# A change to a kernel

A Trainium2 kernel in Tile. Each change is traced through the code before it is run; then its result is given, and at the end why.

## The inputs

From the reference program:

~~~python
D_MODEL = 1024
BATCH = 1
SEQ = 1024
DEPTH = 2
DEC_BATCH = 8
DEC_SEQ = 1
PAST_LEN = 8192
PAGE_SIZE = 128
N_MIXERS = 2
N_CONV_LAYERS = (DEPTH + 1) // 2
N_RWKV_LAYERS = DEPTH // 2
N_META = 16
CONV_WIDTH = 31
CONV_BUF = CONV_WIDTH - 1
HEAD_SIZE = 64
N_HEADS = D_MODEL // HEAD_SIZE
D_FF = 4 * D_MODEL
DECAY_LORA = 64
AAA_LORA = 64
GATE_LORA = 128
RMS_EPS = 1e-6
LN_EPS = 1e-5
GN_EPS = 64e-5
L2_EPS = 1e-12
kernel_name = "hybrid_conformer_conv_rwkv7_step"
_drawn_inputs = setup_inputs
def setup_inputs(seed: int = 0) -> dict:
    key = jax.random.key(seed)
    ks = iter(jax.random.split(key, 64))
    D = D_MODEL
    NC = N_CONV_LAYERS
    NR = N_RWKV_LAYERS
    def nrm(shape, scale):
        return jax.random.normal(next(ks), shape, jnp.float32) * scale
    def uni(shape, lo, hi):
        return jax.random.uniform(next(ks), shape, jnp.float32, lo, hi)
    return {
        "x_prompt": nrm((BATCH, SEQ, D), 1.0),
        "x_sample": nrm((DEC_BATCH, DEC_SEQ, D), 1.0),
        "state_conv": nrm((NC, DEC_BATCH, CONV_BUF, D), 0.5),
        "state_shift": nrm((NR, DEC_BATCH, D), 1.0),
        "state_wkv": nrm((NR, DEC_BATCH, N_HEADS, HEAD_SIZE, HEAD_SIZE), 0.3),
        "meta_tokens": nrm((N_META, D), 1.0),
        "norm_mix": 1.0 + nrm((DEPTH, D), 0.05),
        "norm_mlp": 1.0 + nrm((DEPTH, D), 0.05),
        "norm_final": 1.0 + nrm((D,), 0.05),
        "conv_w_pw1": nrm((NC, D, 2 * D), D ** -0.5),
        "conv_b_pw1": nrm((NC, 2 * D), 0.02),
        "conv_w_dw": nrm((NC, CONV_WIDTH, D), CONV_WIDTH ** -0.5),
        "conv_b_dw": nrm((NC, D), 0.02),
        "conv_ln_g": 1.0 + nrm((NC, D), 0.05),
        "conv_ln_b": nrm((NC, D), 0.02),
        "conv_w_pw2": nrm((NC, D, D), D ** -0.5),
        "conv_b_pw2": nrm((NC, D), 0.02),
        "rwkv_x_mix": uni((NR, 6, D), 0.0, 1.0),
        "rwkv_w_r": nrm((NR, D, D), D ** -0.5),
        "rwkv_w_k": nrm((NR, D, D), D ** -0.5),
        "rwkv_w_v": nrm((NR, D, D), D ** -0.5),
        "rwkv_w_o": nrm((NR, D, D), D ** -0.5),
        "rwkv_w0": uni((NR, D), -3.0, 1.0),
        "rwkv_w1": nrm((NR, D, DECAY_LORA), 0.5 * D ** -0.5),
        "rwkv_w2": nrm((NR, DECAY_LORA, D), 0.5 * DECAY_LORA ** -0.5),
        "rwkv_a0": nrm((NR, D), 0.1),
        "rwkv_a1": nrm((NR, D, AAA_LORA), 0.5 * D ** -0.5),
        "rwkv_a2": nrm((NR, AAA_LORA, D), 0.5 * AAA_LORA ** -0.5),
        "rwkv_g1": nrm((NR, D, GATE_LORA), D ** -0.5),
        "rwkv_g2": nrm((NR, GATE_LORA, D), GATE_LORA ** -0.5),
        "rwkv_k_k": 0.85 + nrm((NR, D), 0.05),
        "rwkv_k_a": 1.0 + nrm((NR, D), 0.05),
        "rwkv_r_k": nrm((NR, N_HEADS, HEAD_SIZE), 0.1),
        "rwkv_gn_g": 1.0 + nrm((NR, D), 0.05),
        "rwkv_gn_b": nrm((NR, D), 0.02),
        "w_mlp_in": nrm((DEPTH, D, D_FF), D ** -0.5),
        "w_mlp_out": nrm((DEPTH, D_FF, D), D_FF ** -0.5),
    }
def setup_inputs(seed=0):
    import zlib
    import numpy as np
    out = dict(_drawn_inputs(seed))
    spreads = {}
    factors = {'conv_b_pw1': 2.681, 'conv_ln_b': 3.063, 'rwkv_gn_g': 3.55, 'rwkv_gn_b': 8.0}
    for name, (base, spread) in spreads.items():
        noise = np.random.default_rng([zlib.crc32(name.encode()), seed]).standard_normal(out[name].shape)
        drawn = base * np.exp(spread * noise) if base else spread * noise
        out[name] = __import__('jax').numpy.asarray(drawn.astype(out[name].dtype))
    for name, factor in factors.items():
        out[name] = (out[name] * factor).astype(out[name].dtype)
    return out
~~~

## The kernel

This version passes the check below. Parts that the changes do not touch are left out, as marked.

~~~python
from contextlib import ExitStack
from itertools import chain
import concourse.bass as bass
import concourse.tile as tile
from concourse import mybir
from concourse.masks import make_identity
F32 = mybir.dt.float32
F32R = mybir.dt.float32r
BF16 = mybir.dt.bfloat16
AF = mybir.ActivationFunctionType
ALU = mybir.AluOpType
AX = mybir.AxisListType
PSUM = bass.MemoryType.PSUM
P = 128
D = 1024
KT = D // P
DFF = 4096
META = 16
SEQ = 1024
DEC = 8
NP_TOK = META + SEQ
T = NP_TOK + DEC
CW = 31
CB = CW - 1
HS = 64
NCH = 1 + SEQ // HS
# ... lines 27 to 30 left out
CHUNKS = [(1, 4), (5, 4), (9, 4), (13, 4)]
N2 = 344
G2 = [(16, 344), (360, 344), (704, 344)]
DECAY_SCALE = 0.6065306597126334
RMS_EPS = 1e-6
LN_EPS = 1e-5
GN_EPS = 64e-5
L2_EPS = 1e-12
HALF = [slice(0, HS), slice(HS, P)]
def hybrid_step(tc, x_prompt, x_sample, state_conv, state_shift, state_wkv, meta_tokens,
# ... lines 41 to 50 left out
    with ctx:
        def pool(stack, name, bufs, **kw):
            return stack.enter_context(tc.tile_pool(name=name, bufs=bufs, reuse_waits="tile", **kw))
        consts = pool(ctx, "consts", 1)
        ident = consts.tile([P, P], F32, name="ident")
        make_identity(nc, ident)
        ones_d = consts.tile([P, P], F32, name="ones_d")
        nc.vector.memset(ones_d, 1.0 / D)
        eps_t = consts.tile([P, 4], F32, name="eps_t")
# ... lines 60 to 62 left out
        d_x2 = dram.tile([P, KT, G0[2][1]], F32, name="d_x2")
        d_h = dram.tile([P, KT, T], F32, name="d_h")
        d_ar = dram.tile([NCH, P, KT, 2 * HS], F32, name="d_ar")
        d_bk = dram.tile([NCH, P, KT, 2 * HS], F32, name="d_bk")
        d_v = dram.tile([NCH, P, KT, HS], F32, name="d_v")
        d_bv = dram.tile([P, KT, T], F32, name="d_bv")
        d_g = dram.tile([P, KT, T], F32, name="d_g")
        d_y = dram.tile([P, KT, T], F32, name="d_y")
        d_z = dram.tile([P, KT, T], F32, name="d_z")
        d_n = dram.tile([NCH, KT, P, 16], F32, name="d_n")
        d_p = dram.tile([NCH, KT, P, 16], F32, name="d_p")
        d_dec = dram.tile([6, DEC, D], F32, name="d_dec")
        d_yd = dram.tile([DEC, D], F32, name="d_yd")
# ... lines 76 to 100 left out
        pvec = consts.tile([P, ntile * P], F32, name="pvec")
        wdw = consts.tile([P, KT, CW], F32, name="wdw")
        def vec(name, i):
            c = col[name] + i
            return pvec[:, c:c + 1]
        cur = {}
        def open_tmp(stack, nmax, tag, bufs=3, **kw):
            cur["n"] = nmax
            cur["tmp"] = pool(stack, f"tmp{tag}", bufs, **kw)
            cur["stat"] = pool(stack, f"stat{tag}", 1, **kw)
        def stat(name, tag, bufs, w=None):
            return cur["stat"].tile([P, w or cur["n"]], F32, name=name, tag=tag, bufs=bufs)
        def open_weights(stack, raw_bufs, bufs, tag):
            cur["raw"] = pool(stack, f"wraw{tag}", raw_bufs)
            cur["wsp"] = pool(stack, f"wsp{tag}", 1)
            cur["bufs"] = bufs
        def split(hi, lo, src, eng_lo):
            nc.scalar.copy(hi, src)
            eng_lo.tensor_sub(lo, src, hi.bitcast(F32))
        def load_w(src, shape, name, eng_lo, tag="w"):
            a, b = shape
            raw = cur["raw"].tile([P, 8 * P], F32, name=f"{name}_raw", tag="raw")
            nc.sync.dma_start(raw[:, :a * b].rearrange("p (a b) -> p a b", a=a), src)
            nb = cur["bufs"][tag]
            hi = cur["wsp"].tile([P, 8 * P], F32R, name=f"{name}_hi", tag=tag + "h", bufs=nb)
            lo = cur["wsp"].tile([P, 8 * P], F32R, name=f"{name}_lo", tag=tag + "l", bufs=nb)
            split(hi[:, :a * b], lo[:, :a * b], raw[:, :a * b], eng_lo)
            v = lambda t: t[:, :a * b].rearrange("p (a b) -> p a b", a=a)
            return v(hi), v(lo)
        def load_col(w, m, name, eng_lo, tag="w"):
            return load_w(w[:, m * P:(m + 1) * P].rearrange("(k p) c -> p k c", p=P), (KT, P), name, eng_lo, tag)
        def mm3(ps, w, act, first, last):
            nc.tensor.matmul(ps, w[0], act[0], start=first, stop=False)
            nc.tensor.matmul(ps, w[1], act[0], start=False, stop=False)
            nc.tensor.matmul(ps, w[0], act[1], start=False, stop=last)
        def bank(name, tag="mm"):
            return cur[tag].tile([P, 512], F32, name=name, tag=tag)
        def dense(w, act, n, name):
            ps = bank(f"ps_{name}")
            for k in range(KT):
                mm3(ps[:, :n], (w[0][:, k, :], w[1][:, k, :]), (act[0][:, k, :n], act[1][:, k, :n]), k == 0, k == KT - 1)
            return ps
        def new_act(pl, name, nmax, tag="act"):
            return (pl.tile([P, KT, nmax], F32R, name=f"{name}_h", tag=f"{tag}h"),
                    pl.tile([P, KT, nmax], F32R, name=f"{name}_l", tag=f"{tag}l"))
        def tt(name, tag):
            return cur["tmp"].tile([P, cur["n"]], F32, name=name, tag=tag)
        def mean_bcast(src, n, name, square):
# ... lines 149 to 161 left out
            return ps
        def rstd_of(ps, n, eps_i, name, tag="rs", bufs=2):
            sd = stat(f"sd_{name}", "sd", 1)
            nc.scalar.activation(sd[:, :n], ps[:, :n], AF.Sqrt, bias=eps_t[:, eps_i:eps_i + 1])
            rs = stat(f"rs_{name}", tag, bufs)
            nc.vector.reciprocal(rs[:, :n], sd[:, :n])
            return rs
        def mlp_in(pl, hv, n, layer, name):
            ah, al = new_act(pl, name, cur["n"])
            for k in range(KT):
                g = vec("norm_mlp", layer * KT + k)
                nc.scalar.activation(ah[:, k, :n], hv[:, k, :], AF.Copy, scale=g)
                nc.vector.scalar_tensor_tensor(al[:, k, :n], hv[:, k, :], g, ah[:, k, :n].bitcast(F32),
                                               op0=ALU.mult, op1=ALU.subtract)
            rs = rstd_of(mean_bcast(hv, n, name, True), n, 0, name, "rsm", 2)
            return ah, al, rs
        def mlp(layer, groups, hid_pool, lag, eng_w, eng_h, fill=None):
            w_in, w_out = w_mlp_in[layer], w_mlp_out[layer]
            nj = DFF // P
            hid = {}
            def inp(j):
                w = load_col(w_in, j, f"wi{layer}_{groups[0][0]}_{j}", eng_w, "wi")
                for gn, hv, n, ah, al, rs in groups:
                    if j % 2 == 0:
                        hid[gn, j // 2] = [hid_pool.tile([P, 2, cur["n"]], F32R, name=f"h{q}{layer}{gn}_{j}", tag=f"h{q}") for q in "hl"]
                    hh, hl = hid[gn, j // 2]
                    ps = dense(w, (ah, al), n, f"in{layer}_{j}_{gn}")
                    r = tt(f"r{layer}_{j}_{gn}", "t1")
                    nc.vector.scalar_tensor_tensor(r[:, :n], ps[:, :n], 0.0, rs[:, :n], op0=ALU.max, op1=ALU.mult)
                    s = tt(f"s{layer}_{j}_{gn}", "t2")
                    nc.scalar.activation(s[:, :n], r[:, :n], AF.Square)
                    split(hh[:, j % 2, :n], hl[:, j % 2, :n], s[:, :n], eng_h)
            def out(b):
                w = [load_w(w_out[j * P:(j + 1) * P, :].rearrange("p (k c) -> p k c", c=P), (KT, P),
                            f"wo{layer}_{groups[0][0]}_{j}", eng_w, "wo") for j in (2 * b, 2 * b + 1)]
                for gn, hv, n, ah, al, rs in groups:
                    hh, hl = hid.pop((gn, b))
                    for m in range(KT):
                        ps = bank(f"out{layer}_{b}_{gn}_{m}")
                        for i in range(2):
                            mm3(ps[:, :n], (w[i][0][:, m, :], w[i][1][:, m, :]), (hh[:, i, :n], hl[:, i, :n]), i == 0, i == 1)
                        nc.vector.tensor_add(hv[:, m, :], hv[:, m, :], ps[:, :n])
            for j in range(nj):
                inp(j)
                b, last = divmod(j - lag, 2)
                if b >= 0 and last:
                    out(b)
                if fill:
                    fill()
            for b in range((nj - 1 - lag + 1) // 2, nj // 2):
                out(b)
        with ExitStack() as l0:
            cur["mm"] = pool(l0, "psum0", 4, space=PSUM)
            cur["x"] = pool(l0, "psx0", 2, space=PSUM)
            psc = pool(l0, "psc", 2, space=PSUM)
            with ExitStack() as s:
                pl = pool(s, "pload", 1)
                stg = [pl.tile([P, P], F32, name=f"stg{i}") for i in range(ntile)]
# ... lines 220 to 224 left out
                wst = pl.tile([CW, D], F32, name="wst")
                nc.scalar.dma_start(wst, conv_w_dw.rearrange("l w c -> (l w) c"))
                for i, t in enumerate(stg):
                    pt = bank("ptp")
                    nc.tensor.transpose(pt[:, :P], t, ident)
                    nc.vector.tensor_copy(pvec[:, i * P:(i + 1) * P], pt[:, :P])
                pt = bank("ptw")
                for k in range(KT):
                    nc.tensor.transpose(pt[:, k * CW:(k + 1) * CW], wst[:, k * P:(k + 1) * P], ident[:CW, :CW])
                nc.vector.tensor_copy(wdw, pt[:, :KT * CW].rearrange("p (k w) -> p k w", k=KT))
            open_tmp(l0, N0, "0")
            residp = pool(l0, "resid0", 2)
            open_weights(l0, 3, {"wi": 3, "wo": 3}, 0)
            upool = pool(l0, "upool", 1)
            actp = pool(l0, "actp0", 2)
            u = [upool.tile([P, KT, CB + N0], F32, name=f"u{g}") for g in range(3)]
            udec = upool.tile([P, KT, DEC], F32, name="udec")
            nc.gpsimd.memset(u[0][:, :, :CB], 0.0)
            h = {}
            def prompt_of(g):
                return min(G0[g][0] + G0[g][1], NP_TOK) - G0[g][0]
            def segments(g):
                c0, n = G0[g]
                out = []
                for c in range(0, n, P):
# ... lines 250 to 252 left out
                    if a < META:
                        parts.append((0, meta_tokens[a:META, :]))
                    lo, hi = max(a, META), min(b, NP_TOK)
                    if hi > lo:
                        parts.append((lo - a, x_prompt[0, lo - META:hi - META, :]))
                    if b > NP_TOK:
                        parts.append((NP_TOK - a, x_sample.rearrange("b t d -> (b t) d")))
                    out.append((c, w, parts))
                return out
            def load_x(pl, g):
                tiles = []
                for i, (c, w, parts) in enumerate(segments(g)):
                    xt = pl.tile([P, D], F32, name=f"xt{g}_{i}", tag="xt")
                    for r0, src in parts:
                        nc.sync.dma_start(xt[r0:r0 + src.shape[0], :], src)
                    junk = pl.tile([P, D], BF16, name=f"xj{g}_{i}", tag="xj", bufs=1)
# ... lines 269 to 273 left out
                return tiles
            def transpose_x(g, tiles, ah, al):
                n = G0[g][1]
                for k in range(KT):
                    ps = bank(f"tx{g}_{k}")
                    for c, w, xt, ss in tiles:
                        nc.tensor.transpose(ps[:, c:c + w], xt[:w, k * P:(k + 1) * P], ident[:w, :w])
                    if g < 2:
                        nc.vector.tensor_copy(h[g][:, k, :n], ps[:, :n])
                    else:
                        t = tt(f"xs{k}", "t1")
                        nc.vector.tensor_copy(t[:, :n], ps[:, :n])
                        nc.sync.dma_start(d_x2[:, k, :], t[:, :n])
                for c, w, xt, ss in tiles:
                    nc.vector.tensor_scalar(xt[:w, :], xt[:w, :], ss[:w, 2:3], None, op0=ALU.mult)
                for k in range(KT):
                    ps = bank(f"tn{g}_{k}")
                    for c, w, xt, ss in tiles:
                        nc.tensor.transpose(ps[:, c:c + w], xt[:w, k * P:(k + 1) * P], ident[:w, :w])
                    gk = vec("norm_mix", k)
                    nc.scalar.activation(ah[:, k, :n], ps[:, :n], AF.Copy, scale=gk)
                    nc.vector.scalar_tensor_tensor(al[:, k, :n], ps[:, :n], gk, ah[:, k, :n].bitcast(F32),
                                                   op0=ALU.mult, op1=ALU.subtract)
            def pw1(g, act):
                n, npr = G0[g][1], prompt_of(g)
                for m in range(KT):
                    wg = load_col(conv_w_pw1[0], KT + m, f"pg{g}_{m}", nc.gpsimd, "wo")
                    wa = load_col(conv_w_pw1[0], m, f"pa{g}_{m}", nc.gpsimd, "wi")
                    pg = dense(wg, act, n, f"g{g}_{m}")
                    sg = tt(f"sg{g}_{m}", "t1")
                    nc.scalar.activation(sg[:, :n], pg[:, :n], AF.Sigmoid, bias=vec("b_pw1", KT + m))
                    pa = dense(wa, act, n, f"a{g}_{m}")
                    nc.vector.scalar_tensor_tensor(u[g][:, m, CB:CB + npr], pa[:, :npr], vec("b_pw1", m),
                                                   sg[:, :npr], op0=ALU.add, op1=ALU.mult)
                    if g < 2:
                        nc.gpsimd.tensor_copy(u[g + 1][:, m, :CB], u[g][:, m, npr:npr + CB])
                    else:
                        nc.vector.scalar_tensor_tensor(udec[:, m, :], pa[:, npr:n], vec("b_pw1", m),
                                                       sg[:, npr:n], op0=ALU.add, op1=ALU.mult)
            def conv(g):
                n, ug = prompt_of(g), u[g]
                for m in range(KT):
                    acc = psc.tile([P, 512], F32, name=f"cv{g}_{m}", tag="cv")
                    nc.vector.tensor_scalar(acc[:, :n], ug[:, m, 0:n], wdw[:, m, 0:1], vec("b_dw", m),
                                            op0=ALU.mult, op1=ALU.add)
                    for j in range(1, CW):
                        nc.vector.scalar_tensor_tensor(acc[:, :n], ug[:, m, j:j + n], wdw[:, m, j:j + 1],
                                                       acc[:, :n], op0=ALU.mult, op1=ALU.add)
                    nc.scalar.copy(ug[:, m, CB:CB + n], acc[:, :n])
            def conv_dec(c, c_col):
                with ExitStack() as s:
                    dp = pool(s, "decw", 1)
                    sd = [cur["raw"].tile([P, D], F32, name=f"sdec{i}", tag="raw")[:4 * CB, :] for i in range(2)]
                    for i in range(2):
                        nc.scalar.dma_start(sd[i], state_conv[0, 4 * i:4 * i + 4].rearrange("b w d -> (b w) d"))
                        for b in range(4):
                            nc.scalar.dma_start(o_conv_sample[0, 4 * i + b, 0:CB - 1, :], sd[i][b * CB + 1:(b + 1) * CB, :])
                    for m in range(KT):
                        win = dp.tile([P, DEC, CW], F32, name=f"win{m}", tag="win", bufs=2)
                        ps = bank(f"pw{m}", "x")
                        for i in range(2):
                            nc.tensor.transpose(ps[:, i * 4 * CB:(i + 1) * 4 * CB], sd[i][:, m * P:(m + 1) * P],
                                                ident[:4 * CB, :4 * CB])
                        nc.scalar.copy(win[:, :, :CB], ps[:, :DEC * CB].rearrange("p (b w) -> p b w", b=DEC))
                        nc.gpsimd.tensor_copy(win[:, :, CB:CW], udec[:, m, :].unsqueeze(2))
                        nc.vector.tensor_mul(win, win, wdw[:, m:m + 1, :].broadcast_to([P, DEC, CW]))
                        rd = dp.tile([P, DEC], F32, name=f"rd{m}", tag="rd", bufs=2)
                        nc.vector.tensor_reduce(rd, win, axis=AX.X, op=ALU.add)
                        nc.scalar.activation(c[:, m, c_col:c_col + DEC], rd, AF.Identity, bias=vec("b_dw", m))
            def conv_states():
                st = cur["raw"].tile([P, D], F32, name="cst", tag="raw")
                sdn = cur["raw"].tile([P, D], F32, name="csd", tag="raw")
                last = prompt_of(2)
                for half in range(2):
                    ps = bank(f"pcs{half}", "x")
                    pd = bank(f"pcd{half}", "x")
                    for q in range(4):
                        m = half * 4 + q
                        nc.tensor.transpose(ps[:CB, q * P:(q + 1) * P], u[2][:, m, last:last + CB], ident)
                        nc.tensor.transpose(pd[:DEC, q * P:(q + 1) * P], udec[:, m, :], ident)
                    nc.scalar.copy(st[:CB, half * 512:(half + 1) * 512], ps[:CB, :])
                    nc.scalar.copy(sdn[:DEC, half * 512:(half + 1) * 512], pd[:DEC, :])
                nc.scalar.dma_start(o_conv_prompt[0, 0], st[:CB, :])
                nc.scalar.dma_start(o_conv_sample[0, :, CB - 1, :], sdn[:DEC, :])
            def ln_silu(g):
# ... lines 359 to 361 left out
                for k in range(KT):
                    nc.vector.tensor_sub(c[:, k, :n], c[:, k, :n], mu[:, :n])
                rs = rstd_of(mean_bcast(c, n, f"va{g}", True), n, 1, f"ln{g}")
                ah, al = new_act(actp, f"ln{g}", N0)
                for k in range(KT):
                    t = tt(f"ln{g}_{k}", "t2")
                    nc.vector.tensor_mul(t[:, :n], c[:, k, :n], rs[:, :n])
                    s = tt(f"sl{g}_{k}", "t1")
                    nc.scalar.activation(s[:, :n], t[:, :n], AF.Silu, scale=vec("ln_g", k), bias=vec("ln_b", k))
                    split(ah[:, k, :n], al[:, k, :n], s[:, :n], nc.gpsimd)
                return ah, al
            def pw2(g, act):
                n = G0[g][1]
                for m in range(KT):
                    w = load_col(conv_w_pw2[0], m, f"p2{g}_{m}", nc.gpsimd, "wi")
                    ps = dense(w, act, n, f"o{g}_{m}")
                    nc.vector.scalar_tensor_tensor(h[g][:, m, :n], ps[:, :n], vec("b_pw2", m), h[g][:, m, :n],
                                                   op0=ALU.add, op1=ALU.add)
            def post(g):
                c0, n = G0[g]
                if g == 2:
                    h[g] = residp.tile([P, KT, N0], F32, name=f"h0_{g}", tag="h")
                    nc.sync.dma_start(h[g][:, :, :n], d_x2)
                pw2(g, ln_silu(g))
                hv = h[g][:, :, :n]
                ah, al, rs = mlp_in(actp, hv, n, 0, f"m0{g}")
                mlp(0, [(str(g), hv, n, ah, al, rs)], hidp, 1, nc.gpsimd, nc.vector)
                for k in range(KT):
                    nc.sync.dma_start(d_h[:, k, c0:c0 + n], hv[:, k, :])
            with ExitStack() as s:
                xin = pool(s, "xin", 3)
                for g in range(3):
                    if g < 2:
                        h[g] = residp.tile([P, KT, N0], F32, name=f"h0_{g}", tag="h")
                    tl = load_x(xin, g)
                    act = new_act(actp, f"hn{g}", N0)
                    transpose_x(g, tl, *act)
                    pw1(g, act)
            hidp = pool(l0, "hidp0", 2)
            conv(0)
            post(0)
            conv(1)
            post(1)
            conv_states()
            conv(2)
            conv_dec(u[2][:, :, CB:], prompt_of(2))
            post(2)
        lm = ctx.enter_context(ExitStack())
        masks = pool(lm, "masks", 1)
        m_ar = masks.tile([P, 2 * HS], F32, name="m_ar")
        nc.gpsimd.memset(m_ar, 1.0)
        for i, op in enumerate((ALU.is_gt, ALU.is_ge)):
            v = m_ar[:HS, i * HS:(i + 1) * HS]
            nc.gpsimd.affine_select(out=v, in_=v, compare_op=op, fill=0.0, base=0, pattern=[[1, HS]], channel_multiplier=-1)
        nc.sync.dma_start(m_ar[HS:, :], m_ar[:HS, :])
        def block_ind(w, name, view):
            nb = P // w
            t = masks.tile([P, nb], F32, name=name)
            nc.gpsimd.memset(t, 1.0)
            nc.gpsimd.affine_select(out=t, in_=t, compare_op=ALU.is_ge, fill=0.0, base=0, pattern=[[-w, nb]], channel_multiplier=1)
            nc.gpsimd.affine_select(out=t, in_=t, compare_op=ALU.is_ge, fill=0.0, base=w - 1, pattern=[[w, nb]], channel_multiplier=-1)
            v = view(t)
            q = masks.tile([P, v.shape[1]], F32, name=name + "q")
            nc.vector.tensor_reduce(q, v, axis=AX.X, op=ALU.add)
            return q
# ... lines 427 to 429 left out
        m_off = masks.tile([P, 32], F32, name="m_off")
        nc.gpsimd.memset(m_off, 0.0)
        nc.vector.tensor_copy(m_off[:, :16], par16[:, 1:2].broadcast_to([P, 16]))
        ident2 = masks.tile([P, HS], F32, name="ident2")
        nc.gpsimd.tensor_copy(ident2, ident[:, :HS])
        nc.gpsimd.tensor_add(ident2, ident2, ident[:, HS:])
        hsum = masks.tile([P, P], F32, name="hsum")
        hmean = masks.tile([P, P], F32, name="hmean")
        nc.vector.memset(hsum, 0.0)
        nc.vector.memset(hmean, 0.0)
        for sl in HALF:
            nc.vector.memset(hsum[sl, sl], 1.0)
            nc.vector.memset(hmean[sl, sl], 1.0 / HS)
        cur["mm"] = pool(lm, "psum1", 3, space=PSUM)
        cur["x"] = pool(lm, "psx1", 2, space=PSUM)
        cur["w"] = pool(lm, "psw", 3, space=PSUM)
        lw = ctx.enter_context(ExitStack())
        wk = pool(lw, "wk", 1, side="right")
        ld = ctx.enter_context(ExitStack())
        open_tmp(ld, N1, "1", 3, side="right")
        PB = [32 * (p // 2) + 2 * (p % 2) for p in range(KT)]
        hsel = masks.tile([P, PB[-1] + P], F32, name="hsel")
        nc.vector.memset(hsel, 0.0)
        for q in range(2):
            nc.vector.memset(hsel[HALF[q], PB[-1] + q:PB[-1] + q + 1], 1.0)
        head_sel = lambda p: hsel[:, PB[-1] - PB[p]:PB[-1] - PB[p] + P]
        hspread = masks.tile([P, 2, P], F32, name="hspread")
        for o in range(2):
            hs = tt(f"hs{o}", "t1")
            nc.vector.memset(hs[:, :P], 0.0)
            for q in range(2):
                nc.vector.memset(hs[HALF[q], :P].rearrange("p (i r) -> p i r", r=32)[:, :, 2 * o + q:2 * o + q + 1], 1.0)
            pt = bank(f"pth{o}", "x")
            nc.tensor.transpose(pt[:, :P], hs[:, :P], ident)
            nc.scalar.copy(hspread[:, o, :], pt[:, :P])
        def spread(ps, r, p):
            rows = slice(32 * (p // 2), 32 * (p // 2) + 32)
            nc.tensor.matmul(ps, hspread[rows, p % 2, :], r[rows], start=True, stop=True, tile_position=(rows.start, 0))
        half = masks.tile([P, 2 * KT], F32, name="half")
# ... lines 469 to 471 left out
        wc = masks.tile([P, KT, NCH], F32, name="wc")
        ddec = masks.tile([P, KT, 6, DEC], F32, name="ddec")
        omka = masks.tile([P, KT], F32, name="omka")
# ... lines 475 to 481 left out
        zt = cur["raw"].tile([P, D], F32, name="zt", tag="raw")[:, :KT * HS].rearrange("p (k t) -> p k t", k=KT)
# ... lines 483 to 487 left out
        tails = [hnp.tile([P, KT, 1], F32, name=f"tail{i}") for i in range(2)]
        nc.gpsimd.memset(tails[0], 0.0)
        def mixer_in(g, tick):
            c0, n = G1[g]
            npr = min(c0 + n, NP_TOK) - c0
            a0 = META if g == 0 else 0
            ch0, ncg = CHUNKS[g]
            nm = lambda s, *a: f"{s}{g}" + "".join(f"_{x}" for x in a)
            smask = hnp.tile([P, N1], F32, name=nm("smask"), tag="smask")
# ... lines 497 to 501 left out
            hx = hnp.tile([P, KT, 1 + N1], F32, name=nm("hx"), tag="hx")
            nc.sync.dma_start(hx[:, :, 1:1 + n], d_h[:, :, c0:c0 + n])
            nc.gpsimd.tensor_copy(hx[:, :, 0:1], tails[g % 2])
            rs = rstd_of(mean_bcast(hx[:, :, 1:], n, nm("d"), True), n, 0, nm("d"))
            xx = hnp.tile([P, KT, N1], F32, name=nm("xx"), tag="xx")
            for k in range(KT):
                nc.vector.scalar_tensor_tensor(hx[:, k, 1:1 + n], hx[:, k, 1:1 + n], vec("norm_mix", KT + k), rs[:, :n],
                                               op0=ALU.mult, op1=ALU.mult)
                nc.vector.tensor_sub(xx[:, k, :npr], hx[:, k, 0:npr], hx[:, k, 1:1 + npr])
            if npr == n:
                nc.gpsimd.tensor_copy(tails[(g + 1) % 2], hx[:, :, npr:npr + 1])
            else:
                sst = cur["raw"].tile([P, D], F32, name="sst", tag="raw")
# ... lines 515 to 520 left out
                so = cur["raw"].tile([P, D], F32, name="so", tag="raw")
                for half in range(2):
                    pv = bank(f"pso{half}", "x")
                    for q in range(4):
                        nc.tensor.transpose(pv[:DEC + 1, q * P:(q + 1) * P], hx[:, half * 4 + q, npr:npr + DEC + 1], ident)
                    nc.scalar.copy(so[:DEC + 1, half * 512:(half + 1) * 512], pv[:DEC + 1, :])
                nc.scalar.dma_start(o_shift_prompt[0], so[0:1, :])
                nc.scalar.dma_start(o_shift_sample[0], so[1:DEC + 1, :])
            def mix(i, k):
                t = tt(nm("mx", i, k), "t2")
                nc.vector.scalar_tensor_tensor(t[:, :n], xx[:, k, :n], vec("x_mix", i * KT + k), hx[:, k, 1:1 + n],
                                               op0=ALU.mult, op1=ALU.add)
                hi, lo = (mixp.tile([P, N1], F32R, name=nm("m" + q, i, k), tag="m" + q) for q in "hl")
                split(hi[:, :n], lo[:, :n], t[:, :n], nc.vector if k % 2 else nc.gpsimd)
                return hi[:, :n], lo[:, :n]
            def mixed(i):
                return [mix(i, k) for k in range(KT)]
            def proj(w, act, wid, name):
                ps = bank(nm("p", name))
                for k in range(KT):
                    mm3(ps[:wid, :n], (w[0][:, k, :], w[1][:, k, :]), act[k], k == 0, k == KT - 1)
                return ps
            lo_ = lambda s: lorap.tile([P, N1], F32R, name=nm(s), tag=s)
            lwa, lg = (lo_("lwah"), lo_("lwal")), (lo_("lgh"), lo_("lgl"))
            lf = lorap.tile([P, N1], F32, name=nm("lf"), tag="lf")
            wr = lambda w: w[0].rearrange("(k p) c -> p k c", p=P)
            ps = proj(load_w(wr(rwkv_w1), (KT, 64), nm("w1"), nc.gpsimd), mixed(1), 64, "w")
            nc.scalar.activation(lf[:64, :n], ps[:64, :n], AF.Tanh)
            ps = proj(load_w(wr(rwkv_a1), (KT, 64), nm("a1"), nc.gpsimd), mixed(4), 64, "a")
            nc.scalar.copy(lf[64:, :n], ps[:64, :n])
            split(lwa[0][:, :n], lwa[1][:, :n], lf[:, :n], nc.gpsimd)
            ps = proj(load_w(wr(rwkv_g1), (KT, P), nm("g1"), nc.gpsimd), mixed(5), P, "g")
            lf2 = lorap.tile([P, N1], F32, name=nm("lf2"), tag="lf")
            nc.scalar.activation(lf2[:, :n], ps[:, :n], AF.Sigmoid)
            split(lg[0][:, :n], lg[1][:, :n], lf2[:, :n], nc.gpsimd)
            def lora2(w, rows, act, name):
                ps = bank(nm("l2", name))
                mm3(ps[:, :n], (w[0][rows], w[1][rows]), (act[0][rows, :n], act[1][rows, :n]), True, True)
                return ps
            def t_(name, p, tag=None, bufs=1):
                return pr.tile([P, N1], F32, name=nm(name, p), tag=tag or name, bufs=bufs)
# ... lines 562 to 566 left out
            def small_w(parts, name):
                raw = w2p.tile([P, P], F32, name=nm("r" + name), tag="r2")
                for rows, src in parts:
                    nc.sync.dma_start(raw[rows], src)
                hi = w2p.tile([P, P], F32R, name=nm("h" + name), tag="h2")
                lo = w2p.tile([P, P], F32R, name=nm("l" + name), tag="l2")
                split(hi, lo, raw, nc.gpsimd)
                return hi, lo
            dd = lambda p, i, src: nc.gpsimd.tensor_copy(ddec[:, p, i, :], src)
            allp = slice(0, P)
            rst = hnp.tile([P, KT, N1], F32, name=nm("rst"), tag="rst")
            kst = hnp.tile([P, KT, N1], F32, name=nm("kst"), tag="kst")
            act = mixed(0)
            for p in range(KT):
                tick()
                ps = proj(load_col(rwkv_w_r[0], p, nm("wr", p), nc.gpsimd), act, P, f"r{p}")
                nc.scalar.copy(rst[:, p, :n], ps[:, :n])
                ps = lora2(small_w([(allp, rwkv_g2[0][:, p * P:(p + 1) * P])], f"g{p}"), allp, lg, f"g{p}")
                gt = t_("gt", p, "vv", 2)
                nc.scalar.copy(gt[:, :n], ps[:, :n])
                nc.sync.dma_start(d_g[:, p, c0:c0 + n], gt[:, :n])
                if npr < n:
                    dd(p, 4, rst[:, p, npr:n])
            act = mixed(2)
            pn = bank(nm("pn"), "x")
            for p in range(KT):
                tick()
                ps = proj(load_col(rwkv_w_k[0], p, nm("wk", p), nc.gpsimd), act, P, f"k{p}")
                nc.scalar.copy(kst[:, p, :n], ps[:, :n])
                sq = t_("sq", p, "rk", 2)
                nc.scalar.activation(sq[:, :n], ps[:, :n], AF.Square, scale=vec("k_k", p))
                nc.tensor.matmul(pn[:, :n], head_sel(p), sq[:, :n], start=p == 0, stop=p == KT - 1)
            r16 = lorap.tile([P, N1], F32, name=nm("r16"), tag="r16")
            nc.vector.tensor_scalar(r16[:, :n], pn[:, :n], L2_EPS * L2_EPS, None, op0=ALU.max)
            nc.scalar.activation(r16[:, :n], r16[:, :n], AF.Sqrt)
            nc.vector.reciprocal(r16[:, :n], r16[:, :n])
            act = mixed(3)
            for p in range(KT):
                tick()
                sl = slice(p * P, (p + 1) * P)
                w2 = small_w([(HALF[0], rwkv_w2[0][:, sl]), (HALF[1], rwkv_a2[0][:, sl])], f"wa{p}")
                wa = pr.tile([P, 2, N1], F32, name=nm("wa", p), tag="wa", bufs=2)
# ... lines 609 to 616 left out
                ex = pr.tile([P, 5, HS + 1], F32, name=nm("ex", p), tag="ex")
                nc.gpsimd.memset(ex[:, :, 0:1], 1.0)
                nc.scalar.activation(ex[:, :ncg, 1:], cols(cum, segs[0]), AF.Exp, scale=-DECAY_SCALE)
                short = (0, META) if g == 0 else (npr, n)
                sw_ = short[1] - short[0]
                if sw_:
                    nc.scalar.activation(ex[:, 4, 1:1 + sw_], cum[:, short[0]:short[1]], AF.Exp, scale=-DECAY_SCALE)
                nc.gpsimd.tensor_copy(wc[:, p, ch0:ch0 + ncg], ex[:, :ncg, HS:HS + 1].rearrange("p c o -> p (c o)"))
                if g == 0:
                    nc.gpsimd.tensor_copy(wc[:, p, 0:1], ex[:, 4, META:META + 1])
                ps = proj(load_col(rwkv_w_v[0], p, nm("wv", p), nc.gpsimd), act, P, f"v{p}")
                vv = t_("vv", p, "vv", 2)
                nc.scalar.copy(vv[:, :n], ps[:, :n])
# ... lines 630 to 639 left out
                ar = pr.tile([P, 5, 2, HS], F32, name=nm("ar", p), tag="ar", bufs=2)
                bk = pr.tile([P, 5, 2, HS], F32, name=nm("bk", p), tag="bk", bufs=2)
                for s in segs:
# ... lines 643 to 647 left out
                    for dst, t in ((d_ar, ar), (d_bk, bk)):
                        d = dst[s[0], :, p, :].rearrange("c r (i t) -> r c i t", i=2)
                        if s[3] == HS:
                            nc.sync.dma_start(dst[s[0], :, p, :].rearrange("c r x -> r c x"),
                                              t[:, s[4]:s[4] + s[2]].rearrange("r c i t -> r c (i t)"))
                        else:
                            nc.sync.dma_start(d[:, 0, :, :s[3]], t[:, s[4], :, :s[3]])
                    nc.sync.dma_start(d_v[s[0], :, p, :s[3]].rearrange("c r t -> r c t"), cols(vv, s))
# ... lines 656 to 667 left out
        for name, shape in (("sv", [P, KT, 2, HS]), ("uv", [P, KT, 2, HS]), ("vf", [P, KT, 2, HS])):
            st[name] = wk.tile(shape, F32, name=name)
# ... lines 670 to 672 left out
        def chunk(c):
            sv, uv, vf = st["sv"], st["uv"], st["vf"]
            w_ = lambda shape, name, tag=None: wk.tile(shape, F32, name=f"{name}{c}", tag=tag or name)
            kv = lambda t: t.rearrange("p (k v) -> p k v", k=KT)
            flat = lambda t: t.rearrange("p k t -> p (k t)")
            Q = [slice(32 * i, 32 * i + 32) for i in range(4)]
# ... lines 679 to 727 left out
            for j in range(15, 0, -1):
                wd = 16 - j
                o = wk.tile([HS, 16, 16], F32, name=f"tt{c}_{j}", tag="tt")[:, :j, :wd]
# ... lines 731 to 753 left out
            def quads(name, pairs, lhs, rhs):
                ps = bank(f"{name}{c}", "w")
                for p in range(KT):
                    for i, o in pairs:
                        nc.tensor.matmul(ps[Q[o], p * 32:(p + 1) * 32], lhs(i, p), rhs(i, p), start=True, stop=True,
                                         tile_position=(32 * i, 32 * o))
                return ps, ps[:, :256].rearrange("p (k t) -> p k t", k=KT)
# ... lines 761 to 802 left out
            if c + 1 < NCH:
                for q in range(2):
                    nc.vector.tensor_add(sv[HALF[q], :, q, :], kv(ps)[HALF[q]], sw[HALF[q]])
            else:
                fs = w_([P, KT, HS], "fs", "w1")
                nc.vector.tensor_add(fs, kv(ps), sw)
                fo = w_([P, KT, HS], "fo", "sw")
                pt = bank("pfs", "w")
                for p in range(KT):
                    for q in range(2):
                        nc.tensor.matmul(pt[HALF[q], p * HS:(p + 1) * HS], fs[HALF[q], p, :], ident[HALF[q], HALF[q]],
                                         start=True, stop=True)
                nc.scalar.copy(flat(fo), pt)
                nc.sync.dma_start(o_wkv_prompt[0, 0].rearrange("(k q) v c -> (q v) k c", q=2), fo)
        PIECES = 8
        def recurrence():
            for c in range(NCH):
                yield from chunk(c)
                st["done"] = c
                yield
        rec = recurrence()
        def advance(n, last):
            for _ in range(n):
                if st["done"] < last:
                    next(rec)
        def decode_step():
            with ExitStack() as s:
                dk = pool(s, "dk", 1)
                dst = cur["raw"].tile([P, D], F32, name="dst", tag="raw")[:6 * DEC, :]
                for half in range(2):
                    pt = bank(f"pdd{half}", "x")
                    for q in range(4):
                        nc.tensor.transpose(pt[:6 * DEC, q * P:(q + 1) * P],
                                            ddec[:, half * 4 + q].rearrange("p i b -> p (i b)"), ident)
                    nc.scalar.copy(dst[:, half * 512:(half + 1) * 512], pt[:6 * DEC, :])
                nc.scalar.dma_start(d_dec.rearrange("i b d -> (i b) d"), dst)
                dq = dk.tile([P, 6, HS], F32, name="dq")
                nc.scalar.dma_start(dq, d_dec.rearrange("i b (h c) -> (b h) i c", c=HS))
                yield
                sa = dk.tile([P, HS], F32, name="sa")
                yd = dk.tile([P, HS], F32, name="yd")
                HV = HS // 16
                s_in = state_wkv[0].rearrange("b h v k -> (b h) v k")
                s_out = o_wkv_sample[0].rearrange("b h v k -> (b h) v k")
                for hv in range(HS // HV):
                    vs = slice(hv * HV, (hv + 1) * HV)
                    if hv % 4 == 0:
                        raw = cur["raw"].tile([P, D], F32, name=f"Sdec{hv}", tag="raw").rearrange("p (v k) -> p v k", k=HS)
                        v4 = slice(hv * HV, (hv + 4) * HV)
                        nc.scalar.dma_start(raw, s_in[:, v4, :])
                    S = raw[:, hv % 4 * HV:(hv % 4 + 1) * HV, :]
                    t4 = dk.tile([P, HV, HS], F32, name=f"t4{hv}", tag="t4")
# ... lines 855 to 864 left out
                    nc.vector.tensor_reduce(yd[:, vs], t4, axis=AX.X, op=ALU.add)
                    if hv % 4 == 3:
                        nc.scalar.dma_start(s_out[:, v4, :], raw)
                    yield
                nc.scalar.dma_start(d_yd.rearrange("b (h c) -> (b h) c", c=HS), yd)
                ydt = cur["raw"].tile([P, D], F32, name="ydt", tag="raw")[:DEC, :]
                nc.scalar.dma_start(ydt, d_yd)
                pt = bank("pyd", "x")
                for k in range(KT):
                    nc.tensor.transpose(pt[:, k * DEC:(k + 1) * DEC], ydt[:, k * P:(k + 1) * P], ident[:DEC, :DEC])
                yds = dk.tile([P, KT, DEC], F32, name="yds")
                nc.scalar.copy(yds.rearrange("p k b -> p (k b)"), pt[:, :KT * DEC])
                nc.scalar.dma_start(d_y[:, :, NP_TOK:], yds)
        for g in range(4):
            mixer_in(g, lambda: advance(1, CHUNKS[g - 1][0] + 3 if g else -1))
        advance(PIECES * NCH, 6)
        ld.close()
        with ExitStack() as l1:
            open_tmp(l1, N2, "2", 2)
            open_weights(l1, 3, {"wi": 3, "wo": 3}, "f")
            residp = pool(l1, "resid1", 2)
            actp = pool(l1, "actp1", 1)
            hidp = pool(l1, "hidp1", 2)
            ep = pool(l1, "ep", 1)
            outp = pool(l1, "outp", 1)
            gfin = outp.tile([P, D], F32, name="gfin")
            nc.gpsimd.dma_start(gfin, norm_final.unsqueeze(0).broadcast_to([P, D]))
            hl = {}
            def norm_gate(g):
                lo, n = G2[g]
                for p in range(KT):
                    e_ = lambda s: ep.tile([P, N2], F32, name=f"{s}{g}_{p}", tag=s)
                    y, bv, gt = e_("ey"), e_("ebv"), e_("egt")
                    for t, src in ((y, d_y), (bv, d_bv), (gt, d_g)):
                        nc.sync.dma_start(t[:, :n], src[:, p, lo:lo + n])
                    ps = bank(f"em{g}{p}", "x")
                    nc.tensor.matmul(ps[:, :n], hmean, y[:, :n], start=True, stop=True)
# ... lines 902 to 905 left out
                    nc.tensor.matmul(ps[:, :n], hmean, sq[:, :n], start=True, stop=True)
                    rs = rstd_of(ps, n, 2, f"e{g}{p}")
                    nc.vector.tensor_mul(y[:, :n], y[:, :n], rs[:, :n])
                    nc.gpsimd.tensor_scalar(y[:, :n], y[:, :n], vec("gn_g", p), vec("gn_b", p), op0=ALU.mult, op1=ALU.add)
                    nc.gpsimd.tensor_add(y[:, :n], y[:, :n], bv[:, :n])
                    nc.vector.tensor_mul(y[:, :n], y[:, :n], gt[:, :n])
                    nc.sync.dma_start(d_z[:, p, lo:lo + n], y[:, :n])
                    yield
            def mixer_out(g):
                lo, n = G2[g]
                h1 = hl[g] = residp.tile([P, KT, N2], F32, name=f"h1_{g}", tag="h")
                nc.sync.dma_start(h1[:, :, :n], d_h[:, :, lo:lo + n])
                z = new_act(actp, f"z{g}", N2)
                for p in range(KT):
                    t = tt(f"zr{g}{p}", "t1")
                    nc.sync.dma_start(t[:, :n], d_z[:, p, lo:lo + n])
                    split(z[0][:, p, :n], z[1][:, p, :n], t[:, :n], nc.vector)
                for m in range(KT):
                    ps = dense(load_col(rwkv_w_o[0], m, f"wo{g}_{m}", nc.gpsimd, "wi"), z, n, f"oo{g}_{m}")
                    nc.vector.tensor_add(h1[:, m, :n], h1[:, m, :n], ps[:, :n])
            def final(g):
                lo, n = G2[g]
                for i in range(0, n, P):
                    w = min(P, n - i)
                    ot = cur["raw"].tile([P, D], F32, name=f"ot{g}_{i}", tag="raw")
                    ss = stat(f"os{g}_{i}", "os", 2, 4)
                    pts = []
                    for hf in range(2):
                        pt = bank(f"pf{g}{i}{hf}", "x")
                        for q in range(4):
                            nc.tensor.transpose(pt[:w, q * P:(q + 1) * P], hl[g][:, hf * 4 + q, i:i + w], ident)
                        nc.scalar.activation(ot[:w, hf * 512:(hf + 1) * 512], pt[:w], AF.Square, accum_out=ss[:w, hf:hf + 1])
                        pts.append(pt)
                    nc.vector.tensor_add(ss[:w, 2:3], ss[:w, 0:1], ss[:w, 1:2])
                    nc.scalar.activation(ss[:w, 3:4], ss[:w, 2:3], AF.Sqrt, scale=1.0 / D, bias=eps_t[:w, 0:1])
                    nc.vector.reciprocal(ss[:w, 2:3], ss[:w, 3:4])
                    for hf, pt in enumerate(pts):
                        cs = slice(hf * 512, (hf + 1) * 512)
                        nc.vector.scalar_tensor_tensor(ot[:w, cs], pt[:w], ss[:w, 2:3], gfin[:w, cs], op0=ALU.mult, op1=ALU.mult)
                    c = lo - META + i
                    np_ = max(0, min(w, SEQ - c))
                    if np_:
                        nc.sync.dma_start(o_y_prompt[0, c:c + np_, :], ot[:np_, :])
                    if np_ < w:
                        nc.sync.dma_start(o_y_sample.rearrange("b t d -> (b t) d"), ot[np_:w, :])
                    yield
            def until(last):
                while st["done"] < last:
                    next(rec)
                    yield
            def filler(gens, n):
                it = chain.from_iterable(gens)
                seen = [0, 0]
                def fill():
                    seen[0] += 1
                    while seen[1] < n * seen[0] / (DFF // P):
                        next(it, None)
                        seen[1] += 1
                return fill, it
            for _ in norm_gate(0):
                pass
            for g, (c0, n) in enumerate(G2):
                mixer_out(g)
                gens = [final(g - 1)] if g else []
                cnt = 3 if g else 0
                if g < 2:
                    last = (11, NCH - 1)[g]
                    gens.append(until(last))
                    cnt += PIECES * (last - st["done"])
                    if g == 1:
                        gens.append(decode_step())
                        cnt += 17
                    gens.append(norm_gate(g + 1))
                    cnt += KT
                hv = hl[g][:, :, :n]
                ah, al, rs = mlp_in(actp, hv, n, 1, f"m1{g}")
                fill, rest = filler(gens, cnt)
                mlp(1, [(str(g), hv, n, ah, al, rs)], hidp, 0, nc.gpsimd, nc.vector, fill)
                for _ in rest:
                    pass
            for _ in final(2):
                pass
        lw.close()
_INS = ['x_prompt', 'x_sample', 'state_conv', 'state_shift', 'state_wkv', 'meta_tokens',
        'norm_mix', 'norm_mlp', 'norm_final', 'conv_w_pw1', 'conv_b_pw1', 'conv_w_dw', 'conv_b_dw',
        'conv_ln_g', 'conv_ln_b', 'conv_w_pw2', 'conv_b_pw2', 'rwkv_x_mix', 'rwkv_w_r', 'rwkv_w_k',
        'rwkv_w_v', 'rwkv_w_o', 'rwkv_w0', 'rwkv_w1', 'rwkv_w2', 'rwkv_a0', 'rwkv_a1', 'rwkv_a2',
        'rwkv_g1', 'rwkv_g2', 'rwkv_k_k', 'rwkv_k_a', 'rwkv_r_k', 'rwkv_gn_g', 'rwkv_gn_b',
        'w_mlp_in', 'w_mlp_out']
_OUTS = [((1, 1024, 1024), 'float32'), ((8, 1, 1024), 'float32'), ((1, 1, 30, 1024), 'float32'),
         ((1, 1, 1024), 'float32'), ((1, 1, 16, 64, 64), 'float32'), ((1, 8, 30, 1024), 'float32'),
         ((1, 8, 1024), 'float32'), ((1, 8, 16, 64, 64), 'float32')]
def kernel(**inputs):
# ... lines 999 to 1003 left out
    for name in _INS:
        a = _np.ascontiguousarray(inputs[name])
        arrays[f"in_{name}_dram"] = a
        args.append(nc.dram_tensor(f"in_{name}_dram", a.shape, mybir.dt.from_np(a.dtype), kind="ExternalInput").ap())
    for i, (shape, dtype) in enumerate(_OUTS):
        dt = mybir.dt.from_np(_np.dtype(dtype))
        args.append(nc.dram_tensor(f"out_{i}_dram", shape, dt, kind="ExternalOutput").ap())
# ... lines 1011 to 1015 left out
~~~

## The check

Each version is built for the chip and then run in the instruction-level simulator with its race detector on. The run must end, and the outputs must be finite and agree with the reference within bounds. A version can fail by a data race, a semaphore race, a deadlock, NaN or inf, wrong values, a read of memory that it has not written, or a refusal by the build. The simulator fills memory that was never written with NaN and refuses most reads of bytes that still belong to an earlier tile. Tile gives a tile its slot at its first write; tiles of one tag take their slots in the order in which the code first writes them, while other ready work may be reordered; a deadlock over slots is found when the kernel is built.

## Change 1, to the kernel above

~~~diff
--- before.py
+++ after.py
@@ -398,13 +398,13 @@
                     transpose_x(g, tl, *act)
                     pw1(g, act)
             hidp = pool(l0, "hidp0", 2)
+            conv_states()
             conv(0)
             post(0)
             conv(1)
-            post(1)
-            conv_states()
             conv(2)
             conv_dec(u[2][:, :, CB:], prompt_of(2))
+            post(1)
             post(2)
         lm = ctx.enter_context(ExitStack())
         masks = pool(lm, "masks", 1)
@@ -440,8 +440,8 @@
         for sl in HALF:
             nc.vector.memset(hsum[sl, sl], 1.0)
             nc.vector.memset(hmean[sl, sl], 1.0 / HS)
-        cur["mm"] = pool(lm, "psum1", 3, space=PSUM)
-        cur["x"] = pool(lm, "psx1", 2, space=PSUM)
+        cur["mm"] = pool(lm, "psum1", 4, space=PSUM)
+        cur["x"] = pool(lm, "psx1", 1, space=PSUM)
         cur["w"] = pool(lm, "psw", 3, space=PSUM)
         lw = ctx.enter_context(ExitStack())
         wk = pool(lw, "wk", 1, side="right")
@@ -531,7 +531,7 @@
                 nc.vector.scalar_tensor_tensor(t[:, :n], xx[:, k, :n], vec("x_mix", i * KT + k), hx[:, k, 1:1 + n],
                                                op0=ALU.mult, op1=ALU.add)
                 hi, lo = (mixp.tile([P, N1], F32R, name=nm("m" + q, i, k), tag="m" + q) for q in "hl")
-                split(hi[:, :n], lo[:, :n], t[:, :n], nc.vector if k % 2 else nc.gpsimd)
+                split(hi[:, :n], lo[:, :n], t[:, :n], nc.gpsimd if k % 3 else nc.vector)
                 return hi[:, :n], lo[:, :n]
             def mixed(i):
                 return [mix(i, k) for k in range(KT)]
@@ -579,7 +579,7 @@
             act = mixed(0)
             for p in range(KT):
                 tick()
-                ps = proj(load_col(rwkv_w_r[0], p, nm("wr", p), nc.gpsimd), act, P, f"r{p}")
+                ps = proj(load_col(rwkv_w_r[0], p, nm("wr", p), nc.vector if p % 2 else nc.gpsimd), act, P, f"r{p}")
                 nc.scalar.copy(rst[:, p, :n], ps[:, :n])
                 ps = lora2(small_w([(allp, rwkv_g2[0][:, p * P:(p + 1) * P])], f"g{p}"), allp, lg, f"g{p}")
                 gt = t_("gt", p, "vv", 2)
@@ -591,7 +591,7 @@
             pn = bank(nm("pn"), "x")
             for p in range(KT):
                 tick()
-                ps = proj(load_col(rwkv_w_k[0], p, nm("wk", p), nc.gpsimd), act, P, f"k{p}")
+                ps = proj(load_col(rwkv_w_k[0], p, nm("wk", p), nc.vector if p % 2 else nc.gpsimd), act, P, f"k{p}")
                 nc.scalar.copy(kst[:, p, :n], ps[:, :n])
                 sq = t_("sq", p, "rk", 2)
                 nc.scalar.activation(sq[:, :n], ps[:, :n], AF.Square, scale=vec("k_k", p))
@@ -880,12 +880,12 @@
         advance(PIECES * NCH, 6)
         ld.close()
         with ExitStack() as l1:
-            open_tmp(l1, N2, "2", 2)
+            open_tmp(l1, N2, "2", 3)
             open_weights(l1, 3, {"wi": 3, "wo": 3}, "f")
             residp = pool(l1, "resid1", 2)
             actp = pool(l1, "actp1", 1)
             hidp = pool(l1, "hidp1", 2)
-            ep = pool(l1, "ep", 1)
+            ep = pool(l1, "ep", 2)
             outp = pool(l1, "outp", 1)
             gfin = outp.tile([P, D], F32, name="gfin")
             nc.gpsimd.dma_start(gfin, norm_final.unsqueeze(0).broadcast_to([P, D]))
@@ -980,7 +980,7 @@
                 hv = hl[g][:, :, :n]
                 ah, al, rs = mlp_in(actp, hv, n, 1, f"m1{g}")
                 fill, rest = filler(gens, cnt)
-                mlp(1, [(str(g), hv, n, ah, al, rs)], hidp, 0, nc.gpsimd, nc.vector, fill)
+                mlp(1, [(str(g), hv, n, ah, al, rs)], hidp, 1, nc.gpsimd, nc.vector, fill)
                 for _ in rest:
                     pass
             for _ in final(2):
~~~

### Trace

1. The diff, hunk by hunk.
 - (a) Layer 0 order: `conv_states()` moves before `conv(0)`, and `conv(2)` and `conv_dec` move before `post(1)`. This touches u[0..2], udec, tag "raw" (3 slots), psx0 tag "x" (2 banks) and psc tag "cv".
 - (b) "psum1" goes 3 to 4 banks and "psx1" goes 2 to 1; "psw" stays at 3.
 - (c) The engine of `split` in `mix` becomes gpsimd when k % 3 is nonzero, else vector.
 - (d), (e) The low-half engine for the w_r and w_k columns becomes vector for odd p.
 - (f) The tmp pool "2" goes 2 to 3 bufs, and "ep" goes 1 to 2.
 - (g) The lag of the layer 1 `mlp` goes 0 to 1; this touches hidp tags "hh" and "hl".

2. Hunk (a), `conv_states`. Does it read u[2] before or after the convolution overwrites it? It transposes `u[2][:, m, last:last + CB]` and `udec[:, m, :]`. Both are written by `pw1(2)`, in the xin loop above. `conv(2)` writes `ug[:, m, CB:CB + n]` later in the program, so the read still gets the gated values. `conv(0)` and `conv(1)` write only u[0] and u[1]. It uses two raw slots of three, and per half two "x" banks of the two in psx0; each is copied out before the next half. This closes.

3. Hunk (a), `conv(2)` before `post(1)`. Who reads u[2] or u[1] in between? `post(1)` works on h[1] and, by its argument, group 1; the lines of `ln_silu` that form c are left out. `conv(1)` reads u[1], whose first CB columns were copied from u[0] inside `pw1(0)`, before any convolution. `conv(2)` reads u[2], whose first CB columns were copied inside `pw1(1)`. `conv_dec` writes `c[:, m, c_col:c_col + DEC]`, past the prompt columns of u[2], and still comes after `conv(2)`. Its pool "decw" opens with the same outer pools open as before, since `post` opens none. Its two `sd` tiles take two of three raw slots, and no weight load stands between. `post(2)` takes h[2] from residp after both earlier `post` calls; with 2 slots it reuses the slot of h[0], whose last use is in `post(0)`. No fault here.

4. Hunk (b), bank count. 4 + 1 + 3 = 8 banks of 2 KiB, which is all of PSUM. The layer 0 pools (4 + 2 + 2) are closed by the exit of l0. The total fits; what remains is whether any user of tag "x" after this point needs two banks live together.

5. The printed users of "x" in the mixer. The `pth{o}` banks are each transposed into and copied out within one trip. The `pso{half}` banks hold four transposes and one copy, one at a time. `pn` is opened at p = 0 by `start=p == 0` and read after p = 7, with `tick()` calls in between that run pieces of `chunk`. The printed `chunk` lines use tag "w"; the others are left out, so this place is neither closed nor a finding.

6. Decode and norm users of "x". `pdd{half}` is copied to dst before the next half. `pyd` is one bank. `em{g}{p}` is one bank. One bank serves each of these.

7. `final(g)` and tag "x". Does `cur["x"]` still mean psx1 there? `open_tmp` sets "n", "tmp" and "stat", `open_weights` sets "raw", "wsp" and "bufs", and the printed l1 lines set neither "mm" nor "x". So `bank(f"pf{g}{i}{hf}", "x")` draws from the pool with one slot.

8. First trip, g = 0, i = 0, w = 128. For hf = 0 four transposes write pf000, which takes the only slot. The Square activation reads it and writes ss[:, 0:1], and `pts.append(pt)` keeps it. For hf = 1 the first transpose into pf001 needs a slot, so it has to wait until every access of pf000 is done.

9. What are the accesses of pf000? The Square, and then in the second loop `nc.vector.scalar_tensor_tensor(ot[:w, cs], pt[:w], ss[:w, 2:3], gfin[:w, cs], ...)` with pt = pf000. That operand ss[:, 2:3] comes from `reciprocal(ss[:w, 2:3], ss[:w, 3:4])`, which reads the Sqrt of ss[:, 2:3], itself `tensor_add(ss[:w, 2:3], ss[:w, 0:1], ss[:w, 1:2])`. Column 1 is the `accum_out` of the Square at hf = 1, which reads pf001.

10. The cycle is thus: transpose into pf001 waits for the release of pf000; the release waits for the final multiply; the multiply waits for the reciprocal; the reciprocal waits for the Square on pf001; and that Square waits for the transpose into pf001. Could reordering help? If the slot went to hf = 1 first the same cycle would hold in mirror form, and tiles of one tag are first written in code order anyway. With two banks the cycle is absent: pf001 has its own slot. Every later trip (i = 128, i = 256 with w = 88, and groups 1 and 2) repeats it. No branch skips it, as `final(0)` is in the filler of g = 1 and the remainder is drained by `for _ in rest`.

11. Hunk (c). k = 0, 3, 6 go to vector and the others to gpsimd. Both hi and lo are SBUF tiles and the source is an SBUF tmp tile, so the rule of the Trainium skill's PSUM page that GpSimd cannot touch PSUM is not met. Legal.

12. Hunks (d), (e). `eng_lo.tensor_sub(lo, src, hi.bitcast(F32))` on vector has two full-height SBUF inputs, both starting at partition 0. The same raw, hi and lo tags and slot counts are used. Nothing is lost.

13. Hunk (f). A [P, 344] fp32 tile is 1376 bytes per partition. The printed `ep` tags ey, ebv and egt add 4128 bytes, and tmp adds one 1376-byte slot per used tag. The wk tiles of `chunk` are left out, so the total cannot be formed; the printed l1 pools hold roughly 49 KiB of split weights, 12 KiB raw, 22 KiB residual, 22 KiB activation and 11 KiB hidden. No refusal follows from the printed lines.

14. Hunk (g), lag 1, nj = 32. At j = 0 hid tile 0 is made. At j = 2, divmod(1, 2) = (0, 1), so `out(0)` runs after tile 1 is made: two slots in use, two present. At j = 4 tile 2 takes the slot of tile 0. At j = 30, divmod(29, 2) = (14, 1) runs `out(14)`. At j = 31, divmod(30, 2) = (15, 0) runs nothing. The tail range is (31 // 2, 16), so `out(15)` runs once. All 16 pairs are covered once each.

15. Weighing. Hunks (a), (c), (d), (e) and (g) hold on the printed lines; (f) has an unformed space total, and `pn` across `tick()` rests on unseen lines. The slot cycle between the two banks of `final` is certain on every schedule and is met when the build assigns slots. The forecast is a deadlock over tag "x" of psx1.

Verdict before the run: it deadlocks (chance of passing: 2 in 100).

### Result

The version deadlocked.

~~~text
DeadlockException: Deadlock detected!
Tile h1_2_30979 (needed by I-30980, InstDMACopy from kernel.py::917) is waiting for a slot of tag 'h' of pool 'resid1' (bufs=2); all of that tag's slots are held by h1_0_22124, h1_1_26073.
Tile ebv2_2_30620 (needed by I-30623, InstDMACopy from kernel.py::899) is waiting for a slot of tag 'ebv' of pool 'ep' (bufs=2); all of that tag's slots are held by ebv2_0_30539, ebv2_1_30561.
Tile egt2_2_30621 (needed by I-30624, InstDMACopy from kernel.py::899) is waiting for a slot of tag 'egt' of pool 'ep' (bufs=2); all of that tag's slots are held by egt2_0_30540, egt2_1_30562.
Tile pf001_26459 (needed by I-26460, InstMatmult from kernel.py::936) is waiting for a slot of tag 'x' of pool 'psx1' (bufs=1); all of that tag's slots are held by pf000_26453.
If the tiles on a line above must be live at the same time, raise bufs= for their tag or give some of them another tag.
  line 1011, in kernel: with tile.TileContext(nc) as tc:
~~~

## Trying a fix

Steps 8 to 10 found it: pf001_26459, the hf = 1 bank, waits for the one slot of 'x' in 'psx1' (bufs=1), held by pf000_26453. The lines on 'h', 'ebv' and 'egt' likely follow from that stall. The second bank can come from "mm".

~~~diff
--- before.py
+++ after.py
@@ -932,5 +932,5 @@
                     pts = []
                     for hf in range(2):
-                        pt = bank(f"pf{g}{i}{hf}", "x")
+                        pt = bank(f"pf{g}{i}{hf}", "mm" if hf else "x")
                         for q in range(4):
                             nc.tensor.transpose(pt[:w, q * P:(q + 1) * P], hl[g][:, hf * 4 + q, i:i + w], ident)
~~~

The two banks of a trip now lie in two pools, so the Square on the second no longer needs the release of the first. The count stays 4 + 1 + 3 = 8. The fills run between whole `dense` or `out` calls, so earlier "mm" banks have already had their last reader in code order. Left-out users of "x", and a space total or fault hidden by the deadlock, remain a modest risk. Chance of passing: 87 in 100.

The patched version passed the check.

The pass confirms that the second bank of a trip can come from "mm", and with it every hunk kept in that combination; no hunk was tested alone, and the patched version was not run on a chip. The patch cures the fault and keeps the pool sizes of the change. It gives up one of four "mm" slots to `final` for part of each trip. The remark on left-out users of "x" was a guess at lines not shown.

## Why change 1 failed

The deciding rule is the slot rule: tiles of one tag are first written in code order, and a tile waits for a slot until the last use of its holder. Before the change the same `final` lines were protected by the 2 slots of "psx1". The "mm" banks opened before a trip of `final` have their last reads before it in code order and do not wait for it, so the bank drawn there closes no cycle.

On a chip. The build stops while the instructions are being ordered, so no program exists and nothing reaches a chip.

The trace in hindsight. The forecast was right. Steps 7 to 10 decided it: `cur["x"]` is still the one-slot pool in the last phase, and the factor for `pf000` depends on `pf001`. One number in step 13 is loose: "roughly 49 KiB of split weights" is four tags times 3 slots times 4096 bytes, 49152 bytes or 48 KiB. It decided nothing. Step 5 (`pn` across `tick()`) and step 13 (space) rested on left-out lines. The patched version keeps "psx1" at 1 and all the larger pools, so its pass settles both doubts: neither stops the kernel.

To carry over. When a tag of any pool, in PSUM or SBUF, loses a slot, list every place that keeps a tile in a Python list or variable while the next tile of that tag is opened. Then check whether the first tile's last read depends on the second tile, as `pts` does here.
